# A change to a kernel

A Trainium2 kernel in raw Bass. Each change is traced through the code before it is run; then its result is given, and at the end why.

## The inputs

From the reference program:

~~~python
D_MODEL = 1024
BATCH = 1
SEQ = 256
DEPTH = 2
CTX_LEN = 256
GRID_W = 64
EPS = 1e-6
BR_WIDTH = D_MODEL // 2
N_BRANCH = 3
DA_SUB = 64
DA_VDIM = 2 * DA_SUB
DA_HEADS = BR_WIDTH // DA_VDIM
DA_QK = DA_HEADS * 2 * DA_SUB
BLOCK_Q = 128
ROPE_BASE = 10000.0
ROPE_NF = DA_SUB // 4
HY_WIDTH = BR_WIDTH
HY_SHORT = 3
HY_BANDS = 16
HY_EMB = 1 + 2 * HY_BANDS
HY_HIDDEN = 64
HY_TARGET = 1e-2
HY_FAST_DECAY = 0.3
HY_SLOW_DECAY = 1.5
HY_MIN_DECAY = math.log(HY_TARGET) / HY_SLOW_DECAY
HY_MAX_DECAY = math.log(HY_TARGET) / HY_FAST_DECAY
GM_WIDTH = BR_WIDTH
GM_GROUPS = 8
GM_CHUNK = 128
COL_K = 0
COL_V = COL_K + DA_QK
COL_Q = COL_V + BR_WIDTH
COL_GA = COL_Q + DA_QK
COL_HY = COL_GA + BR_WIDTH
COL_GB = COL_HY + 3 * HY_WIDTH
COL_GM = COL_GB + BR_WIDTH
COL_GC = COL_GM + 2 * GM_WIDTH
COL_MG = COL_GC + BR_WIDTH
COL_END = COL_MG + N_BRANCH * D_MODEL
DEPTH_2 = 1
HEAD_DIM = 64
ROPE_DIM = HEAD_DIM // 4
ROPE_THETA = 500000.0
NORM_EPS = 1e-6
ATTN_SCALE = HEAD_DIM ** -0.5
def setup_inputs(seed=0):
    out = dict(first_inputs(seed))
    for name, value in second_inputs(seed + 1).items():
        if name != "x":
            out[name + "_2"] = value
    return out
def setup_inputs(seed=0):
    import zlib
    import numpy as np
    out = dict(_drawn_inputs(seed))
    spreads = {}
    factors = {'ada_b': 2.77,
     'da_lambda': 6.628,
     'da_subln': 5.5,
     'hy_short_b': 3.892,
     'gm_ln_g': 8.0,
     'gm_ln_b': 8.0,
     'gm_bs': 3.044,
     'nsa_q_gain_2': 6.534,
     'nsa_kc_gain_2': 8.0,
     'nsa_ks_gain_2': 8.0,
     'nsa_kw_gain_2': 8.0,
     'nsa_pe_k_2': 8.0,
     'nsa_pe_v_2': 3.997,
     'moba_q_gain_2': 6.482,
     'moba_k_gain_2': 7.4,
     'g_ple_2': 3.849}
    for name, (base, spread) in spreads.items():
        noise = np.random.default_rng([zlib.crc32(name.encode()), seed]).standard_normal(out[name].shape)
        drawn = base * np.exp(spread * noise) if base else spread * noise
        out[name] = __import__('jax').numpy.asarray(drawn.astype(out[name].dtype))
    for name, factor in factors.items():
        out[name] = (out[name] * factor).astype(out[name].dtype)
    return out
~~~

## The kernel

This version passes the check below. Parts that the changes do not touch are left out, as marked.

~~~python
import math
from contextlib import ExitStack, contextmanager
import numpy as np
import concourse.bass as bass
from concourse import mybir
F32 = mybir.dt.float32
F32R = mybir.dt.float32r
I32 = mybir.dt.int32
ACT = mybir.ActivationFunctionType
ALU = mybir.AluOpType
AXX = mybir.AxisListType.X
P = 128
D = 1024
KT = D // P
TOK = 256
ALL = 2 * TOK
BR = 512
BT = BR // P
# ... lines 19 to 26 left out
NCMP = 15
NEG = -1e30
# ... lines 29 to 32 left out
def pi_parts():
    parts, rest = [], TWO_PI
    for _ in range(3):
        scale = 2.0 ** (8 - math.ceil(math.log2(rest)))
# ... lines 37 to 40 left out
class Count:
    def __init__(self, sem):
        self.sem, self.off, self.sym = sem, 0, None
    def value(self, k=0):
        v = self.off + k
        return v if self.sym is None else self.sym + v
class Line:
    def __init__(self, eng, sem):
        self.eng, self.count = eng, Count(sem)
    def mark(self, ins):
        ins.then_inc(self.count.sem, 1)
        self.count.off += 1
        return (self.count, self.count.value())
    def wait(self, *marks):
        for m in marks:
            if m is not None:
                self.eng.wait_ge(m[0].sem, m[1])
    def last(self):
        return (self.count, self.count.value())
    def settle(self):
        self.eng.wait_ge(self.count.sem, self.count.value())
class SquareSum:
    def __init__(self, p, n, tiles=KT):
        self.p, self.n, self.tiles, self.k = p, n, tiles, 0
        self.late, self.read = None, [None, None]
    def add(self, src, *waits, mark=None):
        p, k = self.p, self.k
        p.act.wait(self.read[k % 2], *waits)
        a = (mark or p.act.mark)(p.nc.scalar.activation(p.tmp[:, k % 2, 0:self.n], src, ACT.Square))
        self.flush()
        self.late = (k, a)
        self.k += 1
    def flush(self):
        if self.late:
            p, (k, a) = self.p, self.late
            p.pe.wait(a)
            self.read[k % 2] = p.pe.mark(p.nc.tensor.matmul(p.M[0][:, 0:self.n], p.mean_all, p.tmp[:, k % 2, 0:self.n], start=(k == 0), stop=(k == self.tiles - 1)))
            self.late = None
# ... lines 79 to 82 left out
class Program:
    def __init__(self, nc, ctx, ins, out):
        self.nc, self.ctx, self.ins, self.out = nc, ctx, ins, out
        self.act = Line(nc.scalar, self.sem("act"))
        self.dve = Line(nc.vector, self.sem("dve"))
        self.pe = Line(nc.tensor, self.sem("pe"))
        self.hi = Count(self.sem("tile_hi"))
        self.lo = Count(self.sem("tile_lo"))
        self.used = Count(self.sem("tile_used"))
        self.free = Count(self.sem("bank_free"))
        self.arrived = [self.sem(f"tile_arrived{r}") for r in range(RAW)]
        self.split_at = 0
        self.sym_tile = None
        self.loads = {}
        self.fillers = []
        self.ready = None
        self.G = [ctx.enter_context(nc.psum_tensor(f"gemm_bank{i}", [P, 512], F32)) for i in range(4)]
        self.M = [ctx.enter_context(nc.psum_tensor(f"misc_bank{i}", [P, 512], F32)) for i in range(4)]
        sb = self.sb
        self.raw = sb("raw", [P, RAW, 1024])
        self.whi = sb("whi", [P, SPLIT, 1024], F32R)
        self.wlo = sb("wlo", [P, SPLIT, 1024], F32R)
        self.x = sb("x", [P, KT, ALL])
        self.hhi = sb("hhi", [P, KT, ALL], F32R)
        self.hlo = sb("hlo", [P, KT, ALL], F32R)
# ... lines 108 to 114 stand in the diff
        self.stat = sb("stat", [P, 40])
        self.hy_rs = sb("hy_rs", [P, BT])
    def sem(self, name):
        return self.ctx.enter_context(self.nc.semaphore(name))
    def sb(self, name, shape, dt=F32):
        return self.ctx.enter_context(self.nc.sbuf_tensor(name, shape, dt))
    def load(self, name, dst=None, src=None, dt=F32, eng=None):
        src = self.ins[name] if src is None else src
        if dst is None:
            dst = self.sb(name + "_sb", list(src.shape), dt)[:]
        s = self.sem("in_" + name)
        (eng or self.nc.scalar).dma_start(dst, src).then_inc(s, 16)
        self.loads[name] = (dst, s)
        return dst
    def need(self, line, *names):
        for n in names:
            line.eng.wait_ge(self.loads[n][1], 16)
    @contextmanager
    def roll(self, n, **step):
# ... lines 134 to 152 left out
    def fill(self, n=1):
        while n and self.fillers:
            self.fillers.pop(0)()
            n -= 1
    def stream(self):
        sp, w, s_lo = self.nc.sync, self.ins["stream"], self.lo.sem
# ... lines 159 to 168 left out
    def split(self):
# ... lines 170 to 174 left out
        turn = self.plus(t - r) if self.sym_tile is not None else t - r
        act.wait_ge(self.arrived[r], turn * (16 // RAW) + 16)
        if t >= SPLIT:
            act.wait_ge(self.used.sem, self.plus(t - SPLIT + 1))
        act.activation(self.whi[:, s, :], self.raw[:, r, :], ACT.Copy).then_inc(self.hi.sem, 1)
        dve.wait_ge(self.hi.sem, self.plus(t + 1))
        dve.tensor_tensor(self.wlo[:, s, :], self.raw[:, r, :], self.whi[:, s, :].bitcast(F32), ALU.subtract).then_inc(self.lo.sem, 1)
    def tile(self, products):
        self.split()
        t = self.used.off
        self.nc.tensor.wait_ge(self.lo.sem, self.plus(t + 1))
        s = t % SPLIT
        last = products(self.whi[:, s, :], self.wlo[:, s, :])
# ... lines 188 to 190 left out
    def bank(self):
        e = self.free.off
        if e >= 4:
            self.nc.tensor.wait_ge(self.free.sem, self.free.value(-3))
        return self.G[e % 4]
    def release(self, ins):
        ins.then_inc(self.free.sem, 1)
        self.free.off += 1
        return (self.free, self.free.value())
    def three(self, out, w_hi, w_lo, r_hi, r_lo, first, last):
        mm = self.nc.tensor.matmul
        mm(out, w_lo, r_hi, start=first, stop=False)
        mm(out, w_hi, r_lo, start=False, stop=False)
        return mm(out, w_hi, r_hi, start=False, stop=last)
    def feature_tile(self, n, rhs=None, col=0, nk=KT, bank=None):
        r_hi, r_lo = rhs or (self.hhi, self.hlo)
        def products(hi, lo):
            for k in range(nk):
                if self.ready:
                    self.pe.wait(self.ready[k])
                c = slice(col + k * P, col + (k + 1) * P)
                m = self.three(bank[:, 0:n], hi[:, c], lo[:, c], r_hi[:, k, 0:n], r_lo[:, k, 0:n], k == 0, k == nk - 1)
            self.ready = None
            return m
        return products
    def token_gemm(self, ntt, evacuate, width=512):
        banks = []
        def one(g):
            def run():
# ... lines 220 to 223 left out
                def products(hi, lo):
# ... lines 225 to 238 left out
    def feature_gemm(self, tiles, n, evacuate):
        def one(j):
            def run():
                b = self.bank()
                u = self.tile(self.feature_tile(n, bank=b))
                self.release(evacuate(j, b, u))
            return run
        return [one(j) for j in range(tiles)]
    def halves(self, hi, lo, src, scale=1.0, waits=()):
        self.act.wait(*waits)
        a = self.act.mark(self.nc.scalar.activation(hi, src, ACT.Copy, scale=scale))
        self.dve.wait(a)
        return self.dve.mark(self.nc.vector.scalar_tensor_tensor(lo, src, scale, hi.bitcast(F32), ALU.mult, ALU.subtract))
    def rsqrt(self, dst, src, mark, bias=None):
        p = dst.shape[0]
        self.act.wait(mark)
        a = self.act.mark(self.nc.scalar.activation(dst, src, ACT.Sqrt, bias=(self.eps if bias is None else bias)[0:p, :]))
        self.dve.wait(a)
        return self.dve.mark(self.nc.vector.reciprocal(dst, dst))
    def sine(self, dst, arg, tmp, mark, p, big=False, shift=0.0):
# ... lines 259 to 280 left out
        self.ident = self.loads["ident"][0]
        self.ones = self.sb("ones", [P, 1])[:]
        self.eps = self.sb("eps", [P, 1])[:]
        self.zero = self.sb("zero", [P, 1])[:]
# ... lines 285 to 305 left out
        th = self.sb("c_tanh", [P, KT, 2])[:]
# ... lines 307 to 314 left out
        self.A = self.sb("modA", [P, KT, 2])
    def modulation_gemm(self, l, rows):
        nc, act, pe, dve = self.nc, self.act, self.pe, self.dve
        banks = []
# ... lines 319 to 328 left out
                def products(hi, lo):
                    for j in range(2):
                        m = self.three(banks[j][0:2, :], self.chi[:, k, :], self.clo[:, k, :], hi[:, j * 512:(j + 1) * 512], lo[:, j * 512:(j + 1) * 512], k == 0, k == KT - 1)
                    return m
# ... lines 333 to 367 left out
        marks, ready = [None] * KT, []
# ... lines 369 to 394 left out
        self.ready = ready
# ... lines 396 to 407 left out
        src = self.loads["lambda"][0]
# ... lines 409 to 434 left out
        st = self.stat
# ... lines 436 to 522 left out
        scaled = {}
# ... lines 524 to 544 left out
        hid = self.tmp[0:64, 0, 0:TOK]
        arg = self.tmp[0:64, 0, TOK:ALL]
        k = self.tmp[0:64, 1, 0:TOK]
        src = z
# ... lines 549 to 559 left out
        for c, dst in ((0, f), (1, b)):
# ... lines 561 to 570 left out
        sq = self.arena[:, 4:8, :]
# ... lines 572 to 585 left out
        for part, src, dst in ((0, s, self.kre), (1, d, self.kim)):
# ... lines 587 to 682 left out
        freed = [None] * 4
# ... lines 684 to 703 left out
        with self.roll(branches, tile=12, bank=8, act=8, dve=8) as i:
# ... lines 705 to 743 left out
def gate_tile(p, n, slot, yt, j):
# ... lines 745 to 748 left out
    th = p.tmp[:, 3 + j % 2, 0:n]
# ... lines 750 to 756 left out
    hi, lo = p.arena_r[:, slot, 0:n], p.arena_r[:, slot + 4, 0:n]
# ... lines 758 to 760 left out
def rotary_tables(p, mark):
# ... lines 762 to 767 left out
    for slot, shift in ((6, math.pi / 2), (7, 0.0)):
        arg, k, dst = p.tmp[:, 1, 0:TOK], p.tmp[:, 0, 0:TOK], p.x[:, slot, TOK:ALL]
        dve.mark(v.tensor_copy(k, p.loads["pos"][0]))
        dve.settle()
        dve.mark(v.tensor_scalar(arg, k, p.loads["inv_freq"][0], None, ALU.mult))
# ... lines 773 to 778 left out
def block1_layer(p, l, x_mark, sums):
    nc, v, dve, act, pe = p.nc, p.nc.vector, p.dve, p.act, p.pe
    last = l == DEPTH - 1
# ... lines 782 to 808 left out
    rope = p.loads["rope"][0]
# ... lines 810 to 828 left out
    nc.gpsimd.wait_ge(b_mark[0].sem, b_mark[1])
# ... lines 830 to 845 left out
    with p.roll(2, tile=4, bank=4, act=8, dve=8) as i:
        for j in range(4):
            gate_tile(p, n, i * 8 + (8 + j), p.y[:, i * 4 + (4 + j), 0:n], j)
    pe.wait((p.free, p.free.value()))
    def gated(i):
        return (lambda k: arenaR[:, i * 8 + k, 0:n]), (lambda k: arenaR[:, i * 8 + (4 + k), 0:n])
# ... lines 852 to 857 left out
    p.ready = [p.halves(p.hhi[:, k, 0:n], p.hlo[:, k, 0:n], p.y[:, k, 0:n], 0.5) for k in range(KT)]
# ... lines 859 to 878 left out
def second_norm(p, gain, sums):
    v = p.nc.vector
    p.need(p.dve, gain)
# ... lines 882 to 921 stand in the diff
    pool.wait_ge(x_mark[0].sem, x_mark[1])
    p.load("head_spread", p.shared[0:32, 0:1792].rearrange("p (a n) -> p a n", a=14), eng=pool)
    p.load("ck_w2", p.shared[:, 1792:1920].rearrange("p (a n) -> p a n", a=2), eng=pool)
# ... lines 925 to 946 stand in the diff
        act.mark(nc.scalar.activation(VS[:, j, 0:256], b[:, 0:256], ACT.Copy))
# ... lines 948 to 1106 stand in the diff
        u = p.tile(p.feature_tile(TOK, bank=b))
        dve.wait(u)
        sums.add(p.x[:, o, 0:TOK], p.release(v.tensor_tensor(p.x[:, o, 0:TOK], p.x[:, o, 0:TOK], b[:, 0:TOK], ALU.add)))
    h = second_norm(p, "g_ffn", sums)
    ah = R[:, 0:11, :].rearrange("p a (b t) -> p (a b) t", t=TOK)
    al = R[:, 11:22, :].rearrange("p a (b t) -> p (a b) t", t=TOK)
    def ffn_pair(f):
# ... lines 1114 to 1118 left out
        act.eng.wait_ge(p.free.sem, p.free.value(-1))
        th = p.tmp[:, e % 2, 0:TOK]
# ... lines 1121 to 1133 left out
    with p.roll(5, tile=8, bank=4, act=8, dve=8) as i:
        for j in range(4):
            ffn_pair(i * 4 + (2 + j))
    last = (p.free, p.free.value())
    pe.wait(last)
    out_banks = p.G + p.M
    def down(k, first, final):
        def products(hi, lo):
            for o in range(KT):
                c = slice(o * P, (o + 1) * P)
                m = p.three(out_banks[o][:, 0:TOK], hi[:, c], lo[:, c], ah[:, k, :], al[:, k, :], first, final)
            return m
# ... lines 1146 to 1148 left out
    with p.roll(4, tile=4) as i:
# ... lines 1150 to 1154 left out
    act.wait((p.free, p.free.value()))
# ... lines 1156 to 1172 left out
    dve.wait((p.free, p.free.value()))
    outs = []
    for g in range(2):
        def products(hi, lo):
            for o in range(4):
                for k in range(2):
                    c = slice((o * 2 + k) * P, (o * 2 + k + 1) * P)
                    t = slice(k * TOK, (k + 1) * TOK)
                    m = p.three(p.M[o][:, 0:TOK], hi[:, c], lo[:, c], ph[:, t], pl[:, t], k == 0, k == 1)
            return m
# ... lines 1183 to 1190 left out
        pe.wait(d)
        nc.sync.wait_ge(outs[-1][0].sem, outs[-1][1])
        nc.sync.dma_start(p.out[:, 4 * g:4 * g + 4, :], p.x[:, 4 * g:4 * g + 4, 0:TOK]).then_inc(p.stored, 16)
    nc.sync.wait_ge(p.stored, 32)
# ... lines 1195 to 1201 stand in the diff
        p = Program(nc, ctx, ins, out)
        p.stored = p.sem("stored")
        p.load("cond")
        p.load("ident")
# ... lines 1206 to 1213 left out
        for _ in range(AHEAD):
# ... lines 1215 to 1229 left out
        for l in range(DEPTH):
            gated, n = block1_layer(p, l, x_mark, sums)
# ... lines 1232 to 1237 left out
def _columns(w):
    k, n = w.shape
    return w.reshape(k // P, P, n // P, P).transpose(2, 1, 0, 3).reshape(n // P, P, k)
# ... lines 1241 to 1247 left out
def _layout(i):
    tiles = []
    def merged(ws, gates):
        for w, g in zip(ws, gates):
            b, s = _columns(w), _columns(g)
            for pair in range(4):
                tiles.append(np.concatenate([b[2 * pair], b[2 * pair + 1]], axis=1)[None])
                tiles.append(s[2 * pair:2 * pair + 2])
    def ada(l):
        tiles.append(i["ada_w"][l].reshape(KT, P, 3, 1024).transpose(2, 0, 1, 3).reshape(24, P, 1024))
    for l in range(DEPTH):
# ... lines 1259 to 1270 left out
        for g in (3584, 5120):
            tiles.append(_columns(w[:, g:g + 512]))
        merged(list(i["w_branch"][l]), [w[:, 5632 + b * D:5632 + (b + 1) * D] for b in range(3)])
        tiles.append(_columns(i["w_out"][l]))
# ... lines 1275 to 1292 stand in the diff
    tiles.append(np.stack([g, u], axis=1).reshape(2 * FT, P, D))
    tiles.append(i["w_ffn_out_2"][0].reshape(FT, P, D))
    tiles.append(_columns(i["w_ple_gate_2"][0]))
    tiles.append(i["w_ple_proj_2"][0].reshape(2, P, 2, 4, P).transpose(2, 1, 3, 0, 4).reshape(2, P, 1024))
# ... lines 1297 to 1319 left out
    a["head_gain"] = np.stack([np.tile(i[n][0], 2) for n in gains], axis=1)
# ... lines 1321 to 1346 left out
    a["hy_decay"] = np.exp((-lt * deltas).astype(np.float64)).astype(f).reshape(2, P, BR).transpose(1, 0, 2)
    w = 2.0 * math.pi * (np.arange(TOK) + 0.5) / 512.0
    c, s = np.cos(w[None, :] * t[:, None]), -np.sin(w[None, :] * t[:, None])
# ... lines 1350 to 1359 stand in the diff
        for half in range(2):
            hs[half * 64:half * 64 + 64, n, 2 * n + half] = 1.0 / 64
            sp[2 * n + half, n, half * 64:half * 64 + 64] = 1.0
# ... lines 1363 to 1365 left out
def kernel(**inputs):
# ... lines 1367 to 1370 left out
    ins = {n: nc.dram_tensor(f"in_{n}", x.shape, mybir.dt.from_np(x.dtype), kind="ExternalInput").ap() for n, x in arrays.items()}
# ... lines 1372 to 1376 left out
~~~

## The check

Each version is built for the chip and then run in the instruction-level simulator with its race detector on. The run must end, and the outputs must be finite and agree with the reference within bounds. A version can fail by a data race, a semaphore race, a deadlock, NaN or inf, wrong values, a read of memory that it has not written, or a refusal by the build. The simulator fills memory that was never written with NaN and refuses most reads of bytes that still belong to an earlier tile.

## Change 1, to the kernel above

~~~diff
--- before.py
+++ after.py
@@ -108,7 +108,9 @@
         at = nc.sbuf_base
         self.arena = sb("arena", [P, 24, ALL])
         self.arena_r = nc.alloc_sbuf_tensor_at("arena_r", [P, 24, ALL], F32R, offset=at)
+        at = nc.sbuf_base
         self.y = sb("y", [P, 12, ALL])
+        self.y_r = nc.alloc_sbuf_tensor_at("y_r", [P, 12, ALL], F32R, offset=at)
         self.tmp = sb("tmp", [P, 5, ALL])
         self.kre, self.kim = self.y[:, 8:10, :], self.y[:, 10:12, :]
         self.wt = self.y[:, 4:6, :].rearrange("p a (b q) -> p (a b) q", q=TOK)
@@ -882,40 +884,209 @@
     g = p.loads[gain][0]
     m = sums.finish()
     return p.make_h(TOK, lambda k, t: p.dve.mark(v.scalar_tensor_tensor(t, p.x[:, k, 0:TOK], g[:, k:k + 1], p.tmp[:, 2, 0:TOK], ALU.mult, ALU.mult)), None, m)
-def compress(p, z, which, X, xh, xl, hid):
-    nc, v, dve, act, pe = p.nc, p.nc.vector, p.dve, p.act, p.pe
-    pe_t = p.loads[f"pe_{which}"][0]
-    p.need(dve, f"pe_{which}")
-    pair = p.tmp[:, 0, :].rearrange("p (g t) -> p g t", g=2)[:, :, 0:P]
-    for g in range(2):
-        for par in range(2):
-            a = act.mark(nc.scalar.activation(pair[par * 64:par * 64 + 64, g, :], z[g * 64:g * 64 + 64, par::2], ACT.Copy))
-    dve.wait(a)
-    for g in range(2):
-        for jj in range(16):
-            dve.mark(v.tensor_scalar(X[:, jj, g * NCMP:(g + 1) * NCMP], pair[:, g, jj:jj + 8 * (NCMP - 1) + 1:8], pe_t[:, jj:jj + 1], None, ALU.add))
-    dve.settle()
-    m = p.halves(xh[:], xl[:], X, 1.0, (dve.last(),))
-    pe.wait(m)
-    banks = [p.M[1], p.M[2]]
-    for g in range(4):
-        def products(hi, lo):
-            for q in range(4):
-                jj = 4 * g + q
-                for o in range(2):
-                    c = slice(q * 256 + o * P, q * 256 + (o + 1) * P)
-                    r = p.three(banks[o][:, 0:2 * NCMP], hi[:, c], lo[:, c], xh[:, jj, :], xl[:, jj, :], jj == 0, jj == 15)
-            return r
-        u = p.tile(products)
-    act.wait(u)
-    dve.wait(u)
-    th = p.tmp[:, 1, 0:4 * NCMP].rearrange("p (o n) -> p o n", o=2)
-    for o in range(2):
-        a = act.mark(nc.scalar.activation(th[:, o, :], banks[o][:, 0:2 * NCMP], ACT.Tanh, scale=0.5))
-        dve.wait(a)
-        dve.mark(v.scalar_tensor_tensor(th[:, o, :], th[:, o, :], 1.0, banks[o][:, 0:2 * NCMP], ALU.add, ALU.mult))
-    dve.settle()
-    return dve.mark(v.tensor_scalar(hid, th, 0.5, None, ALU.mult))
+class Compress:
+    def __init__(self, p, z, which, X, xh, xl):
+        self.p, self.z, self.which, self.X, self.xh, self.xl = p, z, which, X, xh, xl
+    def prepare(self, *waits):
+        p = self.p
+        nc, v, dve, act = p.nc, p.nc.vector, p.dve, p.act
+        pe_t = p.loads[f"pe_{self.which}"][0]
+        p.need(dve, f"pe_{self.which}")
+        act.wait(*waits)
+        pair = p.tmp[:, 2, 0:2 * P].rearrange("p (g t) -> p g t", g=2)
+        for g in range(2):
+            for par in range(2):
+                a = act.mark(nc.scalar.activation(pair[par * 64:par * 64 + 64, g, :], self.z[g * 64:g * 64 + 64, par::2], ACT.Copy))
+        dve.wait(a, *waits)
+        for g in range(2):
+            for half in range(2):
+                jj = slice(8 * half, 8 * half + 8)
+                blocks = pair[:, g, 8 * half:8 * half + 8 * NCMP].rearrange("p (n b) -> p b n", b=8)
+                dve.mark(v.tensor_tensor(self.X[:, jj, g * NCMP:(g + 1) * NCMP], blocks, pe_t[:, jj].unsqueeze(2).broadcast_to([P, 8, NCMP]), ALU.add))
+        dve.settle()
+        self.ready = p.halves(self.xh[:], self.xl[:], self.X, 1.0, (dve.last(),))
+    def products(self):
+        p = self.p
+        b = p.bank()
+        p.pe.wait(self.ready)
+        for g in range(4):
+            def products(hi, lo):
+                for q in range(4):
+                    jj, c = 4 * g + q, slice(q * 256, (q + 1) * 256)
+                    r = p.three(b[0:2 * NCMP, 0:256], self.xh[:, jj, :], self.xl[:, jj, :], hi[:, c], lo[:, c], jj == 0, jj == 15)
+                return r
+            u = p.tile(products)
+        self.used = u
+        self.rows = p.tmp[0:2 * NCMP, 3, 0:256]
+        p.act.wait(u)
+        linear = p.tmp[0:2 * NCMP, 3, 256:512]
+        p.act.mark(p.nc.scalar.activation(self.rows, b[0:2 * NCMP, 0:256], ACT.Tanh, scale=0.5))
+        a = p.release(p.nc.scalar.activation(linear, b[0:2 * NCMP, 0:256], ACT.Copy))
+        p.dve.wait(a, p.act.last())
+        self.silu = p.dve.mark(p.nc.vector.scalar_tensor_tensor(self.rows, self.rows, 1.0, linear, ALU.add, ALU.mult))
+    def turn(self, hid):
+        p = self.p
+        b = p.bank()
+        p.pe.wait(self.silu)
+        for o in range(2):
+            t = p.nc.tensor.transpose(b[:, o * 2 * NCMP:(o + 1) * 2 * NCMP], self.rows[:, o * P:(o + 1) * P], p.ident[0:2 * NCMP, 0:2 * NCMP])
+        self.turned = p.pe.mark(t)
+        p.act.wait(self.turned)
+        return p.release(p.nc.scalar.activation(hid, b[:, 0:4 * NCMP].rearrange("p (o n) -> p o n", o=2), ACT.Copy, scale=0.5))
+class HeadTiles:
+    SLOTS = [0, 1, 2, 3, 6, 7] + list(range(8, 16))
+    def __init__(self, p, Z, cos, sin):
+        self.p, self.Z, self.cos, self.sin = p, Z, cos, sin
+        self.late, self.n, self.read = None, 0, [None, None]
+        self.sq = p.tmp[:, 0, :].rearrange("p (b t) -> p b t", b=2)
+        self.rot = p.tmp[:, 1, :].rearrange("p (b t) -> p b t", b=2)
+        self.done = {}
+    def tile(self):
+        p, n = self.p, self.n
+        act, L = p.nc.scalar, p.loads
+        b = p.bank()
+        u = p.tile(p.feature_tile(TOK, bank=b))
+        z = self.Z[:, self.SLOTS[n], :]
+        p.act.wait(u, self.read[n % 2])
+        a = p.act.mark(act.activation(z, b[:, 0:TOK], ACT.Identity, bias=p.zero, scale=L["head_gain"][0][:, n:n + 1]))
+        r = p.release(act.activation(self.sq[:, n % 2, :], b[:, 0:TOK], ACT.Square))
+        self.flush()
+        self.late = (n, z, a, r)
+        self.n += 1
+    def flush(self):
+        if not self.late:
+            return
+        p, (n, z, a, r) = self.p, self.late
+        nc, v, L = p.nc, p.nc.vector, p.loads
+        self.late = None
+        turned = p.M[2 + n % 2]
+        p.pe.wait(a, r, self.done.get(n - 2))
+        self.read[n % 2] = p.pe.mark(nc.tensor.matmul(p.M[0][0:32, 0:TOK], L["head_sum"][0][:, n, :], self.sq[:, n % 2, :], start=(n == 0), stop=(n == 13)))
+        q = p.pe.mark(nc.tensor.matmul(turned[:, 0:TOK], L["perm2"][0], z, start=True, stop=True))
+        p.dve.wait(q)
+        p.dve.mark(v.tensor_tensor(self.rot[:, n % 2, :], turned[:, 0:TOK], self.sin, ALU.mult))
+        p.dve.mark(v.tensor_tensor(z, z, self.cos, ALU.mult))
+        p.dve.settle()
+        self.done[n] = p.dve.mark(v.tensor_tensor(z, z, self.rot[:, n % 2, :], ALU.add))
+    def spread(self, hr):
+        p = self.p
+        for m, n in enumerate((4, 5, 10, 11, 12, 13)):
+            z = self.Z[:, self.SLOTS[n], :]
+            s = p.M[2 + m % 2]
+            p.pe.wait(self.done[n - 2] if m < 2 else self.done[("k", m - 2)])
+            q = p.pe.mark(p.nc.tensor.matmul(s[:, 0:TOK], p.loads["head_spread"][0][:, n, :], hr, start=True, stop=True))
+            p.dve.wait(q)
+            p.dve.settle()
+            self.done[("k", m)] = p.dve.mark(p.nc.vector.tensor_tensor(z, z, s[:, 0:TOK], ALU.mult))
+            p.fill()
+class Attention:
+    def __init__(self, p, Z, kcT, vc, VM, VS, factor, gates, cmp_add, YN, YM, ident_r, tri_r):
+        self.p, self.Z, self.kcT, self.vc, self.VM, self.VS = p, Z, kcT, vc, VM, VS
+        self.factor, self.gates, self.cmp_add, self.YN, self.YM = factor, gates, cmp_add, YN, YM
+        self.ident_r, self.tri_r = ident_r, tri_r
+        self.steps = [(i, j, ab) for i in range(2) for j in range(4) for ab in range(2)]
+        a = p.arena
+        self.E = [a[:, 12 + ab, :].rearrange("p (b t) -> p b t", t=TOK) for ab in range(2)]
+        self.E2 = a[:, 14, :].rearrange("p (b t) -> p b t", t=TOK)
+        self.PT = [a[:, 15 + ab, :].rearrange("p (b k q) -> p b k q", b=2, k=2) for ab in range(2)]
+        self.PT2 = a[:, 17, :].rearrange("p (b k q) -> p b k q", b=2, k=2)
+        self.PTc = p.y[0:NCMP, 11, 0:2 * P].rearrange("p (b q) -> p b q", b=2)
+        self.Ec = p.y[:, 11, 2 * P:2 * P + 32].rearrange("p (b n) -> p b n", b=2)
+        self.diag = [p.x[:, 0:3, TOK + ab * P:TOK + ab * P + P] for ab in range(2)]
+        self.stat = [p.stat[:, 12 * ab:12 * ab + 12] for ab in range(2)]
+        self.scored, self.exped, self.scaled, self.turned, self.copied, self.out, self.freed = ({} for _ in range(7))
+    def scores(self, s):
+        i, j, ab = self.steps[s]
+        p, mm = self.p, self.p.nc.tensor.matmul
+        A, B = p.M[2 * ab], p.M[2 * ab + 1]
+        nk = P * (i + 1)
+        r, q_, own = slice(ab * 64, ab * 64 + 64), slice(i * P, (i + 1) * P), slice(i * P, nk)
+        p.pe.wait(self.freed.get(s - 2))
+        for kind, (qt, kt) in enumerate(((j, 6), (j, 7), (8 + j, 12 + j))):
+            bank, c = (A, kind * nk) if kind < 2 else (B, 0)
+            mm(bank[:, c:c + nk], self.Z[r, qt, q_], self.Z[r, kt, 0:nk], start=True, stop=False)
+            mm(bank[:, c + i * P:c + nk], self.ident_r, self.tri_r, start=False, stop=True)
+        mm(B[:, TOK:TOK + NCMP], self.Z[r, j, q_], self.kcT[r, 0, 0:NCMP], start=True, stop=False)
+        self.scored[s] = p.pe.mark(mm(B[:, TOK:TOK + NCMP], p.ident, self.cmp_add[:, i, :], start=False, stop=True))
+    def maxima(self, s):
+        i, j, ab = self.steps[s]
+        p, v, dve = self.p, self.p.nc.vector, self.p.dve
+        A, B, st, nk = p.M[2 * ab], p.M[2 * ab + 1], self.stat[ab], P * (i + 1)
+        dve.wait(self.scored[s])
+        dve.settle()
+        dve.mark(v.tensor_reduce(st[:, 0:2], A[:, 0:2 * nk].rearrange("p (b n) -> p b n", b=2), AXX, ALU.max, negate=True))
+        dve.mark(v.tensor_reduce(st[:, 2:3], B[:, 0:nk], AXX, ALU.max, negate=True))
+        dve.mark(v.tensor_reduce(st[:, 3:4], B[:, TOK:TOK + NCMP], AXX, ALU.max, negate=True))
+        dve.settle()
+        self.scored[s] = dve.mark(v.tensor_tensor(st[:, 0:4], st[:, 0:4], self.factor[:, i, j, ab, :], ALU.mult))
+    def exponentials(self, s):
+        i, j, ab = self.steps[s]
+        p, act = self.p, self.p.act
+        A, B, st, nk = p.M[2 * ab], p.M[2 * ab + 1], self.stat[ab], P * (i + 1)
+        act.wait(self.scored[s], self.turned.get(s - 2))
+        for c, (dst, src) in enumerate(((self.E[ab][:, 0, 0:nk], A[:, 0:nk]), (self.E[ab][:, 1, 0:nk], A[:, nk:2 * nk]),
+                                        (self.E2[:, ab, 0:nk], B[:, 0:nk]), (self.Ec[:, ab, 0:NCMP], B[:, TOK:TOK + NCMP]))):
+            self.exped[s] = act.mark(p.nc.scalar.activation(dst, src, ACT.Exp, bias=st[:, c:c + 1], scale=self.factor[:, i, j, ab, c:c + 1], accum_out=st[:, 4 + c:5 + c]))
+    def weights(self, s):
+        i, j, ab = self.steps[s]
+        p, v, dve, st = self.p, self.p.nc.vector, self.p.dve, self.stat[ab]
+        dve.wait(self.exped[s])
+        dve.mark(v.tensor_scalar(st[:, 4:8], st[:, 4:8], 1e-30, None, ALU.max))
+        dve.settle()
+        dve.mark(v.reciprocal(st[:, 8:12], st[:, 4:8]))
+        dve.settle()
+        dve.mark(v.tensor_tensor(st[:, 8:12], st[:, 8:12], self.gates[:, i, j, ab, :], ALU.mult))
+        dve.settle()
+        dve.mark(v.tensor_tensor(self.diag[ab], p.ident.unsqueeze(1).broadcast_to([P, 3, P]), st[:, 8:11].unsqueeze(2).broadcast_to([P, 3, P]), ALU.mult))
+        self.scaled[s] = dve.mark(v.tensor_scalar(self.Ec[:, ab, 0:NCMP], self.Ec[:, ab, 0:NCMP], st[:, 11:12], None, ALU.mult))
+    def turn(self, s):
+        i, j, ab = self.steps[s]
+        p, mm = self.p, self.p.nc.tensor.matmul
+        A, B = p.M[2 * ab], p.M[2 * ab + 1]
+        p.pe.wait(self.scaled[s])
+        for kind, (bank, src) in enumerate(((A, self.E[ab][:, 0, :]), (A, self.E[ab][:, 1, :]), (B, self.E2[:, ab, :]))):
+            for kt in range(i + 1):
+                c = (kind % 2) * TOK + kt * P
+                mm(bank[:, c:c + P], src[:, kt * P:(kt + 1) * P], self.diag[ab][:, kind, :], start=True, stop=True)
+        self.turned[s] = p.pe.mark(p.nc.tensor.transpose(B[0:NCMP, TOK:TOK + P], self.Ec[:, ab, 0:NCMP], p.ident))
+        p.act.wait(self.turned[s], self.out.get(s - 2))
+        p.dve.wait(self.turned[s])
+        act = p.nc.scalar.activation
+        n = i + 1
+        p.act.mark(act(self.PT[ab][:, :, 0:n, :], A[:, :].rearrange("p (b k q) -> p b k q", b=2, k=2)[:, :, 0:n, :], ACT.Copy))
+        a = p.act.mark(act(self.PT2[:, ab, 0:n, :], B[:, 0:TOK].rearrange("p (k q) -> p k q", k=2)[:, 0:n, :], ACT.Copy))
+        d = p.dve.mark(p.nc.vector.tensor_copy(self.PTc[:, ab, :], B[0:NCMP, TOK:TOK + P]))
+        self.copied[s] = (a, d)
+    def values(self, s):
+        i, j, ab = self.steps[s]
+        p, mm = self.p, self.p.nc.tensor.matmul
+        A, B, o, q_ = p.M[2 * ab], p.M[2 * ab + 1], slice(ab * 64, ab * 64 + 64), slice(i * P, (i + 1) * P)
+        hd = (2 * j + ab) * 64
+        p.pe.wait(*self.copied[s])
+        mm(A[o, 0:P], self.vc[0:NCMP, o], self.PTc[:, ab, :], start=True, stop=False)
+        for kind in range(2):
+            for kt in range(i + 1):
+                mm(A[o, 0:P], self.VS[:, kt, kind * P + ab * 64:kind * P + ab * 64 + 64], self.PT[ab][:, kind, kt, :], start=False, stop=(kind == 1 and kt == i))
+        for kt in range(i + 1):
+            m = mm(B[o, 0:P], self.VM[:, kt, hd:hd + 64], self.PT2[:, ab, kt, :], start=(kt == 0), stop=(kt == i))
+        self.out[s] = p.pe.mark(m)
+        p.dve.wait(self.out[s])
+        p.dve.mark(p.nc.vector.tensor_copy(self.YN[o, j, q_], A[o, 0:P]))
+        self.freed[s] = p.dve.mark(p.nc.vector.tensor_copy(self.YM[o, j, q_], B[o, 0:P]))
+    def run(self):
+        n = len(self.steps)
+        for s in range(n + 1):
+            if s < n:
+                self.scores(s)
+            if s:
+                self.weights(s - 1)
+            if s < n:
+                self.maxima(s)
+                self.exponentials(s)
+            if s:
+                self.turn(s - 1)
+                self.p.fill()
+                self.values(s - 1)
 def block2(p, x_mark, sums):
     nc, v, dve, act, pe = p.nc, p.nc.vector, p.dve, p.act, p.pe
     pool = nc.gpsimd
@@ -925,22 +1096,66 @@
     p.load("cv_w2", p.shared[:, 1920:2048].rearrange("p (a n) -> p a n", a=2), eng=pool)
     p.load("ple", p.y[:, 8, :], eng=pool)
     L = {k: m[0] for k, m in p.loads.items()}
-    p.need(dve, "head_gain", "causal", "cmp_add", "cmp_keep")
-    p.need(pe, "perm2", "head_sum", "head_spread", "block_mean", "ck_w2", "cv_w2")
+    p.need(act, "head_gain", "causal")
+    p.need(dve, "head_gain", "cmp_any")
+    p.need(pe, "perm2", "head_sum", "head_spread", "block_mean", "ck_w2", "cv_w2", "cmp_add")
     cos, sin, trig_mark = p.trig
     dve.wait(x_mark, trig_mark)
     act.wait(x_mark)
     h = second_norm(p, "g_mix", sums)
+    ident_r, tri_r = p.y_r[:, 9, 0:P], p.y_r[:, 9, P:2 * P]
+    act.mark(nc.scalar.activation(ident_r, p.ident, ACT.Copy))
+    act.mark(nc.scalar.activation(tri_r, L["causal"], ACT.Copy))
     Z = p.arena[:, 0:8, :].rearrange("p a (b t) -> p (a b) t", t=TOK)
-    pe.wait(h)
-    p.ready = None
-    with p.roll(4, tile=4, bank=4) as i:
-        for j in range(4):
-            b = p.bank()
-            u = p.tile(p.feature_tile(TOK, bank=b))
-            act.wait(u)
-            p.release(nc.scalar.activation(Z[:, i * 4 + j, :], b[:, 0:TOK], ACT.Copy))
-    z_mark = (p.free, p.free.value())
+    for z in (4, 5):
+        b = p.bank()
+        u = p.tile(p.feature_tile(TOK, bank=b))
+        act.wait(u)
+        p.release(nc.scalar.activation(Z[:, z, :], b[:, 0:TOK], ACT.Copy))
+        z_mark = (p.free, p.free.value())
+    X = p.y[:, 10, 0:32 * NCMP].rearrange("p (a n) -> p a n", a=16)
+    xh, xl = p.sb("cmp_xh", [P, 16, 2 * NCMP], F32R), p.sb("cmp_xl", [P, 16, 2 * NCMP], F32R)
+    hid = p.sb("cmp_hid", [P, 2, 2 * NCMP])[:]
+    heads = HeadTiles(p, Z, cos, sin)
+    ck, cv = Compress(p, Z[:, 4, :], "k", X, xh, xl), Compress(p, Z[:, 5, :], "v", X, xh, xl)
+    b = p.M[1]
+    ck.prepare(z_mark)
+    for _ in range(3):
+        heads.tile()
+    ck.products()
+    cv.prepare(ck.used)
+    for _ in range(2):
+        heads.tile()
+    m = ck.turn(hid)
+    heads.tile()
+    pe.wait(m)
+    kcT = p.sb("kc_t", [P, 2, 16])[:]
+    kc, kc_r = kcT[:, 0, 0:NCMP], kcT[:, 1, 0:NCMP]
+    for g in range(2):
+        for o in range(2):
+            q = nc.tensor.matmul(b[g * 64:g * 64 + 64, 0:NCMP], L["ck_w2"][:, o, :], hid[:, o, g * NCMP:(g + 1) * NCMP], start=(o == 0), stop=(o == 1))
+        q = pe.mark(q)
+    act.wait(q)
+    act.mark(nc.scalar.activation(kc, b[:, 0:NCMP], ACT.Copy))
+    kc_sq = act.mark(nc.scalar.activation(kc_r, b[:, 0:NCMP], ACT.Square))
+    cv.products()
+    for _ in range(2):
+        heads.tile()
+    pe.wait(kc_sq)
+    kc_sum = pe.mark(nc.tensor.matmul(b[:, 0:NCMP], L["block_mean"], kc_r, start=True, stop=True))
+    m = cv.turn(hid)
+    heads.tile()
+    pe.wait(m)
+    vc = p.sb("vc", [16, P])[:]
+    for g in range(2):
+        for o in range(2):
+            q = nc.tensor.matmul(b[0:NCMP, P + g * 64:P + g * 64 + 64], hid[:, o, g * NCMP:(g + 1) * NCMP], L["cv_w2"][:, o, :], start=(o == 0), stop=(o == 1))
+    q = pe.mark(q)
+    act.wait(q)
+    vc_mark = act.mark(nc.scalar.activation(vc[0:NCMP, :], b[0:NCMP, P:2 * P], ACT.Copy))
+    for _ in range(5):
+        heads.tile()
+    heads.flush()
     VM, VS = p.arena[:, 8:10, :], p.arena[:, 10:12, :]
     gate = p.sb("gate2", [P, 2, 24])[:]
     def values_gates(j, b):
@@ -948,159 +1163,89 @@
         return nc.scalar.activation(gate[:, j, :], b[:, 256:280], ACT.Tanh, scale=0.5)
     p.fillers += p.token_gemm(2, lambda j, b: nc.scalar.activation(VM[:, j, :], b[:, :], ACT.Copy))
     p.fillers += p.token_gemm(2, values_gates, 280)
-    p.fill(8)
-    a = (p.free, p.free.value())
+    sel = [p.arena[:, 18 + n // 2, (n % 2) * TOK:(n % 2) * TOK + TOK] for n in range(12)] + [p.y[:, n, TOK:ALL] for n in range(4, 8)]
+    def branch_gate(n, b, u):
+        act.wait(u)
+        return nc.scalar.activation(sel[n], b[:, 0:TOK], ACT.Tanh, scale=0.5)
+    p.fillers += p.feature_gemm(16, TOK, branch_gate)
+    hr = p.tmp[0:32, 4, 0:TOK]
+    act.wait(heads.read[1], kc_sum)
+    act.mark(nc.scalar.activation(hr, p.M[0][0:32, 0:TOK], ACT.Sqrt, bias=p.eps[0:32, :]))
+    a = act.mark(nc.scalar.activation(kc_r, b[:, 0:NCMP], ACT.Sqrt, bias=p.eps))
     dve.wait(a)
+    m = dve.mark(v.reciprocal(hr, hr))
+    dve.mark(v.reciprocal(kc_r, kc_r))
+    dve.settle()
+    kc_done = dve.mark(v.scalar_tensor_tensor(kc, kc, L["head_gain"][:, 14:15], kc_r, ALU.mult, ALU.mult))
+    p.fill(2)
+    pe.wait(m, vc_mark)
+    for i in range(2):
+        t = pe.mark(nc.tensor.transpose(b[:, 2 * P + 32 * i:2 * P + 32 * i + 32], hr[:, i * P:(i + 1) * P], p.ident[0:32, 0:32]))
+    factor = p.x[:, 3, TOK:TOK + 64].rearrange("p (i j a c) -> p i j a c", i=2, j=4, a=2)
+    gates = p.x[:, 3, TOK + 64:TOK + 128].rearrange("p (i j a c) -> p i j a c", i=2, j=4, a=2)
+    dve.wait(t)
+    for i in range(2):
+        for c, row in ((0, 0), (1, 0), (2, 12), (3, 0)):
+            rows = b[:, 2 * P + 32 * i + row:2 * P + 32 * i + row + 8].rearrange("p (j a) -> p j a", a=2)
+            f = dve.mark(v.tensor_scalar(factor[:, i, :, :, c], rows, 0.125, None, ALU.mult))
+    pe.wait(f)
+    p.rope(kc, NCMP, cos[:, 31::16], sin[:, 31::16], L["perm2"], kc_done, b, p.tmp[:, 3, :])
+    p.fill(2)
+    heads.spread(hr)
+    g_mark = (p.free, p.free.value())
+    dve.wait(g_mark)
     dve.mark(v.tensor_scalar(gate, gate, 1.0, 0.5, ALU.add, ALU.mult))
-    X = p.y[:, 10, 0:32 * NCMP].rearrange("p (a n) -> p a n", a=16)
-    xh, xl = p.sb("cmp_xh", [P, 16, 2 * NCMP], F32R), p.sb("cmp_xl", [P, 16, 2 * NCMP], F32R)
-    hid = p.sb("cmp_hid", [P, 2, 2 * NCMP])[:]
-    act.wait(z_mark)
-    act.settle()
-    pe.wait(a)
-    m = compress(p, Z[:, 4, :], "k", X, xh, xl, hid)
-    pe.wait(m)
-    kcT = p.sb("kc_t", [P, 2, 16])[:]
-    b = p.M[0]
-    for g in range(2):
-        for o in range(2):
-            q = nc.tensor.matmul(b[g * 64:g * 64 + 64, 0:NCMP], L["ck_w2"][:, o, :], hid[:, o, g * NCMP:(g + 1) * NCMP], start=(o == 0), stop=(o == 1))
-        q = pe.mark(q)
-    act.wait(q)
-    a = act.mark(nc.scalar.activation(kcT[:, 0, 0:NCMP], b[:, 0:NCMP], ACT.Copy))
-    a = act.mark(nc.scalar.activation(kcT[:, 1, 0:NCMP], b[:, 0:NCMP], ACT.Square))
-    pe.wait(a)
-    q = pe.mark(nc.tensor.matmul(b[:, 0:NCMP], L["block_mean"], kcT[:, 1, 0:NCMP], start=True, stop=True))
-    m = p.rsqrt(kcT[:, 1, 0:NCMP], b[:, 0:NCMP], q)
+    dve.mark(v.memset(gates[:, :, :, :, 2], 1.0))
     dve.settle()
-    dve.mark(v.scalar_tensor_tensor(kcT[:, 0, 0:NCMP], kcT[:, 0, 0:NCMP], L["head_gain"][:, 14:15], kcT[:, 1, 0:NCMP], ALU.mult, ALU.mult))
-    p.rope(kcT[:, 0, 0:NCMP], NCMP, cos[:, 31::16], sin[:, 31::16], L["perm2"], dve.last(), b, p.tmp[:, 3, :])
-    act.wait(dve.last())
-    m = compress(p, Z[:, 5, :], "v", X, xh, xl, hid)
-    pe.wait(m)
-    vc = p.sb("vc", [16, P])[:]
-    for g in range(2):
-        for o in range(2):
-            q = nc.tensor.matmul(b[0:NCMP, g * 64:g * 64 + 64], hid[:, o, g * NCMP:(g + 1) * NCMP], L["cv_w2"][:, o, :], start=(o == 0), stop=(o == 1))
-    q = pe.mark(q)
-    act.wait(q)
-    act.mark(nc.scalar.activation(vc[0:NCMP, :], b[0:NCMP, 0:P], ACT.Copy))
-    tiles = [0, 1, 2, 3, 6, 7] + list(range(8, 16))
-    pe.wait(act.last())
-    done = [None, None]
-    for n, zt in enumerate(tiles):
-        act.wait(done[n % 2])
-        a = act.mark(nc.scalar.activation(p.tmp[:, n % 2, 0:TOK], Z[:, zt, :], ACT.Square))
-        pe.wait(a)
-        done[n % 2] = pe.mark(nc.tensor.matmul(b[0:32, 0:TOK], L["head_sum"][:, n, :], p.tmp[:, n % 2, 0:TOK], start=(n == 0), stop=(n == 13)))
-    hr = p.tmp[0:32, 2, 0:TOK]
-    m = p.rsqrt(hr, b[0:32, 0:TOK], done[1])
-    pe.wait(m)
-    dve.settle()
-    last_use = [None] * 4
-    for n, zt in enumerate(tiles):
-        s, r = p.M[1 + n % 2], p.M[0 if n % 2 else 3]
-        pe.wait(last_use[n % 2])
-        q = pe.mark(nc.tensor.matmul(s[:, 0:TOK], L["head_spread"][:, n, :], hr, start=True, stop=True))
-        dve.wait(q)
-        d = dve.mark(v.scalar_tensor_tensor(Z[:, zt, :], Z[:, zt, :], L["head_gain"][:, n:n + 1], s[:, 0:TOK], ALU.mult, ALU.mult))
-        dve.settle()
-        last_use[n % 2] = p.rope(Z[:, zt, :], TOK, cos, sin, L["perm2"], d, r, p.tmp[:, 3 + n % 2, :])
+    by_head = gate.rearrange("p i (a j k) -> p i j a k", a=2, j=4)
+    for i in range(2):
+        for c, k in ((0, 1), (1, 2)):
+            dve.mark(v.tensor_copy(gates[:, i, :, :, c], by_head[:, i, :, :, k]))
+        dve.mark(v.tensor_scalar(gates[:, i, :, :, 3], by_head[:, i, :, :, 0], L["cmp_any"][:, i:i + 1], None, ALU.mult))
     qk = dve.last()
-    Sm = p.arena[:, 12:15, :].rearrange("p a (b t) -> p (a b) t", t=TOK)
-    PT = p.arena[:, 15:18, :].rearrange("p a (b k q) -> p a b k q", b=2, k=2)
-    Sc = p.sb("s_cmp", [P, 2, 16])[:]
-    PTc = p.y[0:16, 11, 0:2 * P].rearrange("p (b q) -> p b q", b=2)
+    pe.wait(qk)
+    act.wait(qk)
     YN = p.y[:, 0:2, :].rearrange("p a (b t) -> p (a b) t", t=TOK)
     YM = p.y[:, 2:4, :].rearrange("p a (b t) -> p (a b) t", t=TOK)
-    st = p.stat
-    banks_read = None
-    for i in range(2):
-        nk = P * (i + 1)
-        q_ = slice(i * P, (i + 1) * P)
-        for j in range(4):
-            pe.wait(qk, banks_read)
-            for ab in range(2):
-                r = slice(ab * 64, ab * 64 + 64)
-                for kind, (qt, kt) in enumerate(((j, 6), (j, 7), (8 + j, 12 + j))):
-                    c = (kind % 2) * nk
-                    nc.tensor.matmul(p.M[2 * ab + kind // 2][:, c:c + nk], Z[r, qt, q_], Z[r, kt, 0:nk], start=True, stop=True)
-                q = nc.tensor.matmul(p.M[2 * ab + 1][:, TOK:TOK + NCMP], Z[r, j, q_], kcT[r, 0, 0:NCMP], start=True, stop=True)
-                q = pe.mark(q)
-            dve.wait(q)
-            mask = L["causal"][:, TOK - nk:TOK].unsqueeze(1).broadcast_to([P, 2, nk])
-            for ab in range(2):
-                two, one = p.M[2 * ab], p.M[2 * ab + 1]
-                dve.mark(v.scalar_tensor_tensor(Sm[:, 3 * ab:3 * ab + 2, 0:nk], two[:, 0:2 * nk].rearrange("p (b n) -> p b n", b=2), 0.125, mask, ALU.mult, ALU.add))
-                dve.mark(v.scalar_tensor_tensor(Sm[:, 3 * ab + 2, 0:nk], one[:, 0:nk], 0.125, L["causal"][:, TOK - nk:TOK], ALU.mult, ALU.add))
-                dve.mark(v.scalar_tensor_tensor(Sc[:, ab, 0:NCMP], one[:, TOK:TOK + NCMP], 0.125, L["cmp_add"][:, i, :], ALU.mult, ALU.add))
-            ckeep = L["cmp_keep"][:, i:i + 1, :].broadcast_to([P, 2, NCMP])
-            dve.settle()
-            dve.mark(v.tensor_reduce(st[:, 0:6], Sm[:, :, 0:nk], AXX, ALU.max, negate=True))
-            d = dve.mark(v.tensor_reduce(st[:, 6:8], Sc[:, :, 0:NCMP], AXX, ALU.max, negate=True))
-            act.wait(d)
-            for r in range(6):
-                act.mark(nc.scalar.activation(Sm[:, r, 0:nk], Sm[:, r, 0:nk], ACT.Exp, bias=st[:, r:r + 1], accum_out=st[:, 8 + r:9 + r]))
-            for ab in range(2):
-                a = act.mark(nc.scalar.activation(Sc[:, ab, 0:NCMP], Sc[:, ab, 0:NCMP], ACT.Exp, bias=st[:, 6 + ab:7 + ab]))
-            dve.wait(a)
-            dve.mark(v.tensor_tensor(Sc[:, :, 0:NCMP], Sc[:, :, 0:NCMP], ckeep, ALU.mult))
-            dve.settle()
-            dve.mark(v.tensor_reduce(st[:, 14:16], Sc[:, :, 0:NCMP], AXX, ALU.add))
-            dve.settle()
-            dve.mark(v.tensor_scalar(st[:, 8:16], st[:, 8:16], 1e-30, None, ALU.max))
-            dve.settle()
-            dve.mark(v.reciprocal(st[:, 16:24], st[:, 8:16]))
-            dve.settle()
-            for kind, cols in ((1, slice(16, 20, 3)), (2, slice(17, 21, 3)), (0, slice(22, 24))):
-                c0 = j * 3 + kind
-                dve.mark(v.tensor_tensor(st[:, cols], st[:, cols], gate[:, i, c0:c0 + 13:12], ALU.mult))
-            dve.settle()
-            dve.mark(v.tensor_tensor(Sm[:, :, 0:nk], Sm[:, :, 0:nk], st[:, 16:22].unsqueeze(2).broadcast_to([P, 6, nk]), ALU.mult))
-            d = dve.mark(v.tensor_tensor(Sc[:, :, 0:NCMP], Sc[:, :, 0:NCMP], st[:, 22:24].unsqueeze(2).broadcast_to([P, 2, NCMP]), ALU.mult))
-            pe.wait(d)
-            for kind in range(3):
-                for ab in range(2):
-                    for kt in range(i + 1):
-                        c = (ab * 2 + kt) * P
-                        nc.tensor.transpose(p.M[kind][:, c:c + P], Sm[:, 3 * ab + kind, kt * P:(kt + 1) * P], p.ident)
-            for ab in range(2):
-                q = nc.tensor.transpose(p.M[3][0:NCMP, ab * P:(ab + 1) * P], Sc[:, ab, 0:NCMP], p.ident)
-            q = pe.mark(q)
-            act.wait(q)
-            dve.wait(q)
-            for kind in range(3):
-                a = act.mark(nc.scalar.activation(PT[:, kind, :, 0:i + 1, :], p.M[kind][:, :].rearrange("p (b k q) -> p b k q", b=2, k=2)[:, :, 0:i + 1, :], ACT.Copy))
-            d = dve.mark(v.tensor_copy(PTc[0:NCMP, :, :], p.M[3][0:NCMP, 0:2 * P].rearrange("p (b q) -> p b q", b=2)))
-            pe.wait(a, d)
-            for ab in range(2):
-                o = slice(ab * 64, ab * 64 + 64)
-                for kind in range(2):
-                    for kt in range(i + 1):
-                        nc.tensor.matmul(p.M[0][o, 0:P], VS[:, kt, kind * P + ab * 64:kind * P + ab * 64 + 64], PT[:, kind, ab, kt, :], start=(kind == 0 and kt == 0), stop=False)
-                nc.tensor.matmul(p.M[0][o, 0:P], vc[0:NCMP, o], PTc[0:NCMP, ab, :], start=False, stop=True)
-                for kt in range(i + 1):
-                    hd = 2 * j + ab
-                    q = nc.tensor.matmul(p.M[1][o, 0:P], VM[:, kt, hd * 64:hd * 64 + 64], PT[:, 2, ab, kt, :], start=(kt == 0), stop=(kt == i))
-            q = pe.mark(q)
-            dve.wait(q)
-            dve.mark(v.tensor_copy(YN[:, j, q_], p.M[0][:, 0:P]))
-            banks_read = dve.mark(v.tensor_copy(YM[:, j, q_], p.M[1][:, 0:P]))
-    act.wait(banks_read)
+    att = Attention(p, Z, kcT, vc, VM, VS, factor, gates, L["cmp_add"], YN, YM, ident_r, tri_r)
+    att.run()
+    assert not p.fillers
+    last = att.freed[15]
+    act.wait(last)
     dve.settle()
     R = p.arena_r
+    both = []
     for br, Y in enumerate((YN, YM)):
-        for k in range(BT):
-            m = p.halves(R[:, br * 8 + k, 0:TOK], R[:, br * 8 + 4 + k, 0:TOK], Y[:, k, :])
-    pe.wait(m)
-    dve.wait(m)
-    def gated(i):
-        return (lambda k: R[:, i * 8 + k, 0:TOK]), (lambda k: R[:, i * 8 + (4 + k), 0:TOK])
-    m = p.merge(2, TOK, gated)
-    act.wait(m)
-    dve.wait(m)
-    p.ready = [p.halves(p.hhi[:, k, 0:TOK], p.hlo[:, k, 0:TOK], p.y[:, k, 0:TOK], 0.5) for k in range(KT)]
-    pe.wait(m)
+        both.append([p.halves(R[:, br * 8 + k, 0:TOK], R[:, br * 8 + 4 + k, 0:TOK], Y[:, k, :]) for k in range(BT)])
+    dve.wait((p.free, p.free.value()))
+    acc = p.arena[:, 0:8, TOK:ALL]
+    ready = []
+    for pair in range(4):
+        for br in range(2):
+            banks = [p.bank()]
+            p.nc.tensor.wait_ge(p.free.sem, p.free.value(-2))
+            banks.append(p.G[(p.free.off + 1) % 4])
+            def terms(hi, lo):
+                for o in range(2):
+                    for k in range(BT):
+                        if pair == 0:
+                            pe.wait(both[br][k])
+                        c = slice((o * BT + k) * P, (o * BT + k + 1) * P)
+                        m = p.three(banks[o][:, 0:TOK], hi[:, c], lo[:, c], R[:, br * 8 + k, 0:TOK], R[:, br * 8 + 4 + k, 0:TOK], k == 0, k == BT - 1)
+                return m
+            u = p.tile(terms)
+            dve.wait(u)
+            for o in range(2):
+                n = 2 * pair + o
+                dst = p.tmp[:, o, 0:TOK] if br else acc[:, n, :]
+                p.release(v.scalar_tensor_tensor(dst, sel[br * 8 + n], 1.0, banks[o][:, 0:TOK], ALU.add, ALU.mult))
+        dve.wait((p.free, p.free.value()))
+        for o in range(2):
+            n = 2 * pair + o
+            d = dve.mark(v.tensor_tensor(acc[:, n, :], acc[:, n, :], p.tmp[:, o, 0:TOK], ALU.add))
+            dve.settle()
+            ready.append(p.halves(p.hhi[:, n, 0:TOK], p.hlo[:, n, 0:TOK], acc[:, n, :], 0.5, (d,)))
+    p.ready = ready
     sums = SquareSum(p, TOK)
     for o in range(KT):
         b = p.bank()
@@ -1195,7 +1340,7 @@
 SMALL = ["norm_pre0", "norm_post0", "ada_b0", "norm_pre1", "norm_post1", "ada_b1", "lambda",
          "rope", "perm1", "subln0", "subln1", "hy_z"] + \
     [f"hy_{n}{l}" for l in range(2) for n in ("w1", "b1", "w2", "b2", "freq", "sw", "bias")] + \
-    ["inv_freq", "head_gain", "causal", "cmp_add", "cmp_keep", "perm2", "head_sum",
+    ["inv_freq", "head_gain", "causal", "cmp_add", "cmp_any", "perm2", "head_sum",
      "block_mean", "pe_k", "pe_v", "g_mix", "g_ffn", "g_ple"]
 def program(nc, ins, out):
     with ExitStack() as ctx:
@@ -1275,18 +1420,18 @@
     w = i["w_in_2"][0]
     order = [h for j in range(4) for h in (j, 4 + j)]
     heads = np.concatenate([np.arange(h * 64, h * 64 + 64) for h in order])
-    tiles.append(_columns(w[:, heads]))
-    for c in (512, 640, 768, 1024):
+    for c in (512, 640):
         tiles.append(_columns(w[:, c:c + P]))
-    tiles.append(_columns(w[:, 1304:1816]))
-    tiles.append(_columns(w[:, 1816:2328]))
+    qk = np.concatenate([_columns(w[:, heads])] + [_columns(w[:, a:b]) for a, b in ((768, 896), (1024, 1152), (1304, 1816), (1816, 2328))])
+    ck, cv = (i[n][0].reshape(4, 4, P, 256).transpose(0, 2, 1, 3).reshape(4, P, 1024) for n in ("nsa_ck_w1_2", "nsa_cv_w1_2"))
+    tiles += [qk[0:3], ck, qk[3:6], cv, qk[6:14]]
     tiles.append(_rows(w[:, 2328:2840]))
     vsg = np.zeros((D, 512), w.dtype)
     vsg[:, 0:128], vsg[:, 128:256], vsg[:, 256:280] = w[:, 896:1024], w[:, 1152:1280], w[:, 1280:1304]
     tiles.append(_rows(vsg))
-    for n in ("nsa_ck_w1_2", "nsa_cv_w1_2"):
-        tiles.append(i[n][0].reshape(4, 4, P, 256).transpose(0, 2, 1, 3).reshape(4, P, 1024))
-    merged([i["w_up_nsa_2"][0][heads], i["w_up_moba_2"][0]], [w[:, 2840:3864], w[:, 3864:4888]])
+    tiles.append(_columns(w[:, 2840:4888]))
+    ups = [_columns(u).reshape(4, 2, P, BR).transpose(0, 2, 1, 3).reshape(4, P, 1024) for u in (i["w_up_nsa_2"][0][heads], i["w_up_moba_2"][0])]
+    tiles.append(np.stack(ups, axis=1).reshape(8, P, 1024))
     tiles.append(_columns(i["w_out_2"][0]))
     f = i["w_ffn_in_2"][0]
     g, u = _columns(f[:, :D_FF]), _columns(f[:, D_FF:])
@@ -1350,10 +1495,10 @@
     a["dft"] = np.concatenate([c, s], axis=1).astype(f).reshape(2, P, 512).transpose(1, 0, 2)
     a["idft"] = (np.concatenate([c.T, s.T], axis=0) / TOK).astype(f).reshape(4, P, TOK).transpose(1, 0, 2)
     q, k = np.arange(P)[:, None], np.arange(P)[None, :]
-    a["causal"] = np.concatenate([np.zeros((P, P), f), np.where(k <= q, 0.0, NEG).astype(f)], axis=1)
+    a["causal"] = np.where(k <= q, 0.0, NEG).astype(f)
     end = np.arange(NCMP) * 16 + 31
     keep = (end[None, None, :] <= (np.arange(P)[:, None, None] + P * np.arange(2)[None, :, None]))
-    a["cmp_keep"], a["cmp_add"] = keep.astype(f), np.where(keep, 0.0, NEG).astype(f)
+    a["cmp_any"], a["cmp_add"] = keep[:, :, 0].astype(f), np.where(keep, 0.0, NEG).astype(f)
     hs = np.zeros((P, 14, 32), f)
     sp = np.zeros((32, 14, P), f)
     for n in range(14):
~~~

### Trace

1. Inventory, hunk by hunk.
- `y_r`: an F32R alias at `y`'s base.
- `Compress`: pair in `tmp` slot 2, rows in slot 3, `X` in `y` slot 10, one G bank per product group and one per turn.
- `HeadTiles`: `tmp` slots 0 and 1, M[0] for sums, M[2]/M[3] for rotation, `Z` slots.
- `Attention`: banks A=M[2ab] and B=M[2ab+1], arena 12..17, `y` slot 11, `x[:, 0:4, TOK:]`, `stat[0:24]`.
- `block2`: M[1] for the compressed keys and values, `sel` gates in arena 18..23 and `y` 4..7, and a new two-branch merge.
- Host: tile order, `cmp_any`, square `causal`.

2. Does `y_r` take space or overlap live data? It starts at the `sbuf_base` where `y` then starts, so it adds no bytes. `ident_r`/`tri_r` fill slot 9 columns 0:256. Slot 8 is `ple`, 10 is `X`, 11 is `PTc`/`Ec`; YN/YM use 0..3 and `sel` uses 4..7 from TOK. These are disjoint. Both aliases are written by ACT as F32R before PE reads them under that name.

3. Tile order. Code: 2 (z 4,5), 3 heads, 4 ck, 2+1 heads, 4 cv, 2+1+5 heads. Host: 512 and 640, `qk[0:3]`, ck, `qk[3:6]`, cv, `qk[6:14]`. These agree. Then 4+4 token tiles, 16 gates and 8 ups packed pair-major then branch. Total is 2+14+8+8+16+8=56. The old total is 16+8+8+24=56, so later ring positions are unchanged.

4. Fillers: 8+16=24. Pops: 2+2, six in `spread`, sixteen offered in `run`. Ten are gone before attention, covering all eight value and gate fillers; the other fourteen empty inside `run`. The assert holds. `g_mark` is taken after those ten, DVE waits it, and `pe.wait(qk)` gives PE the same order for VM/VS.

5. Banks. Releases: 2+14+4+4+16+16=56, a multiple of 4. In the merge, `bank()` waits value(-3) and the second bank value(-2), exactly the release four places earlier for each. ACT releases until attention ends; DVE releases only after `dve.wait((p.free, ...))`, so no increment can stand in for another.

6. Compress. Old index jj+8n; new 8·half+b+8n with n to 14, last element 8+7+112=127. It fits. Second use: `cv.prepare(ck.used)` holds ACT and DVE until PE has read `xh`/`xl`. Output is `b[0:30, 0:256]`, stationary width 30. Rows are transposed to [128, 30] twice and scaled 0.5. `hid` is rewritten only after `turned`, which follows the PE reads of the first `hid`.

7. HeadTiles trips. n=0: ACT writes z and sq[0]; flush does nothing. n=1: flush(0) starts the M[0] group. n=2: ACT waits read[0]. n=7: flush(6) waits done[4] for M[2]. Final flush n=13 stops the group. DVE multiplies z only after `dve.wait(q)` and settles before the add. In `spread`, m=0 waits only done[2] although M[2] was last read for n=12. Is that a race? `pe.wait(f)` came earlier, and f is a later DVE count than done[13]. The order is present.

8. M[1]. The kc matmuls come first, Copy and Square read them, `pe.wait(kc_sq)` precedes `kc_sum`, and vc goes to columns 128..255. Its start flag clears bits, not the kc_sum data, as the Trainium skill's PSUM page states. ACT's Sqrt is waited through m before the transposes into columns 256..319. DVE's factor reads finish before rope through `pe.wait(f)`.

9. Arithmetic. Queries stay unnormalised; `factor` is 0.125 times rows 2j+a, or 12+2j+a for the second kind of query, matching SLOTS. Keys n=4,5,10..13 are normalised. Gates (a j k) match the old offsets j*3+kind+12a.

10. Fully masked compressed rows: scores equal -1e30, bias is the rounded product of 1e30 and factor. The separately rounded product gives zero and exp 1, and `cmp_any` clears it. The Trainium skill's ScalarE page describes one fused rounding, which could leave a residue near 1e22 and make inf times 0. Which arithmetic the simulator uses is not shown, so this remains a risk rather than a finding.

11. PSUM flags in `scores`: each start clears bits of a finished group, and the mask matmul follows its own start directly, so it adds. `values` opens A with vc and then adds VS; B is separate. The row tiles of ab=0 and ab=1 use different banks.

12. Attention, s=0: PE scores into M[0], M[1]; DVE maxima; ACT exponentials. s=1 uses M[2], M[3] while weights(0), turn(0) and values(0) run. s=2 waits freed[0]. E reuse waits turned(s-2), PT waits out(s-2), and PTc on DVE waits out(s-2). `diag` reuse is covered because DVE waited turned(s-2). At s=16 only the tail of step 15 runs. Every DVE chain through `st` has a settle.

13. In `turn`, ACT copies A, then `B[:, 0:TOK]`; DVE copies `B[0:NCMP, TOK:TOK + P]` after the same `turned` mark. Can they overlap? Nothing orders them, and quadrant 0 of B is shared. The Trainium skill's PSUM page counts read against read as a collision on silicon. DVE's short copy starts with ACT's long copy of A (M[0] or M[2]), so it usually ends before ACT reaches B, unless fewer elements or a late DVE shift it. The bytes are disjoint and neither access writes PSUM; whether the detector charges such a pair is not shown. This is the largest exposure.

14. Merge. R takes arena 0..15 columns 0:256, `acc` takes 0..7 columns 256:512, and `sel` starts at 18. All old readers ended before `att.freed[15]`. The acc add waits both releases. `hhi` halves wait d, which follows all feature-tile reads. The 0.5 factor is applied once.

15. Weighing: layout, counters, reuse waits and flags close. What stays open is the unordered ACT/DVE read pair in bank B (a possible B) and fused rounding on masked rows (a possible E). Neither is certain from the printed lines. The riskiest new write is the reuse of M[0]/M[1] by `scores(s)`, closed by `p.pe.wait(self.freed.get(s - 2))`. The forecast is a pass.

Verdict before the run: it passes the check (chance of passing: 66 in 100).

### Result

The version produced NaN or inf.

~~~text
NonfiniteError: dt.float32@misc_bank1_set+256:[[512, 128], [1, 15]]_acted has 210 nonfinite elements, 10.9375%
~~~

## Why change 1 failed

Another version passed the same check. Against the failing version:

~~~diff
--- before.py
+++ after.py
@@ -1050,19 +1050,17 @@
                 mm(bank[:, c:c + P], src[:, kt * P:(kt + 1) * P], self.diag[ab][:, kind, :], start=True, stop=True)
         self.turned[s] = p.pe.mark(p.nc.tensor.transpose(B[0:NCMP, TOK:TOK + P], self.Ec[:, ab, 0:NCMP], p.ident))
         p.act.wait(self.turned[s], self.out.get(s - 2))
-        p.dve.wait(self.turned[s])
         act = p.nc.scalar.activation
         n = i + 1
         p.act.mark(act(self.PT[ab][:, :, 0:n, :], A[:, :].rearrange("p (b k q) -> p b k q", b=2, k=2)[:, :, 0:n, :], ACT.Copy))
-        a = p.act.mark(act(self.PT2[:, ab, 0:n, :], B[:, 0:TOK].rearrange("p (k q) -> p k q", k=2)[:, 0:n, :], ACT.Copy))
-        d = p.dve.mark(p.nc.vector.tensor_copy(self.PTc[:, ab, :], B[0:NCMP, TOK:TOK + P]))
-        self.copied[s] = (a, d)
+        p.act.mark(act(self.PT2[:, ab, 0:n, :], B[:, 0:TOK].rearrange("p (k q) -> p k q", k=2)[:, 0:n, :], ACT.Copy))
+        self.copied[s] = p.act.mark(act(self.PTc[:, ab, :], B[0:NCMP, TOK:TOK + P], ACT.Copy))
     def values(self, s):
         i, j, ab = self.steps[s]
         p, mm = self.p, self.p.nc.tensor.matmul
         A, B, o, q_ = p.M[2 * ab], p.M[2 * ab + 1], slice(ab * 64, ab * 64 + 64), slice(i * P, (i + 1) * P)
         hd = (2 * j + ab) * 64
-        p.pe.wait(*self.copied[s])
+        p.pe.wait(self.copied[s])
         mm(A[o, 0:P], self.vc[0:NCMP, o], self.PTc[:, ab, :], start=True, stop=False)
         for kind in range(2):
             for kt in range(i + 1):
@@ -1498,7 +1496,7 @@
     a["causal"] = np.where(k <= q, 0.0, NEG).astype(f)
     end = np.arange(NCMP) * 16 + 31
     keep = (end[None, None, :] <= (np.arange(P)[:, None, None] + P * np.arange(2)[None, :, None]))
-    a["cmp_any"], a["cmp_add"] = keep[:, :, 0].astype(f), np.where(keep, 0.0, NEG).astype(f)
+    a["cmp_any"], a["cmp_add"] = keep[:, :, 0].astype(f), np.where(keep | ~keep[:, :, 0:1], 0.0, NEG).astype(f)
     hs = np.zeros((P, 14, 32), f)
     sp = np.zeros((32, 14, P), f)
     for n in range(14):
~~~

The message names a [128, 15] activation output whose source is `misc_bank1` at column 256. That is `B[:, TOK:TOK + NCMP]` for ab=0, so the instruction is the compressed `ACT.Exp` in `exponentials`. The step is likely i=0, where queries 0 to 30 keep no block.

There the old `cmp_add` is -1e30 in all fifteen columns, which swallows the score. `maxima` turns the negated maximum into a bias of fl(1e30·factor). The activation then forms factor·(-1e30) + bias.

Rule, from the ScalarE skill page: scale and bias apply as one fused multiply-add with a single rounding. The rounding error of the bias therefore survives. It is up to about 5e21 when the product is near 1e29, and its sign varies by row. A positive residue gives exp = inf and a negative one gives 0. The count fits: 210 = 14·15, that is 14 of the 31 masked rows, and 210/1920 = 10.9375%.

`cmp_any` comes too late, because `weights` would already form inf·0 = NaN.

The repair `np.where(keep | ~keep[:, :, 0:1], 0.0, NEG)` leaves empty rows unmasked, so their scores are ordinary and `cmp_any` zeroes them by a real product. This is a cure. A chip would be harmed too, since the page measured the fused form on trn2 (this kernel not run there).

The trace in hindsight. Step 10 reached the cause and then let it go. It took "the separately rounded product gives zero" as a live alternative and called the simulator's arithmetic unknown, although it had just cited the page's single rounding. That page settles the chip. The remaining work was to apply it to `bias=st[:, c:c + 1], scale=self.factor[...]` for a row whose `cmp_add` is all NEG. About half of the 31 rows can then be expected to get a positive residue, so the overflow was near certain.

The removed code shows the contrast. It scaled by 0.125 on the vector engine into `Sc`, took the maximum of `Sc` itself, and used Exp without a scale, so the difference was exactly zero before `ckeep`.

Step 13 ranked the ACT/DVE read pair in bank B as the largest exposure. The PSUM page does make it a hazard on a chip, but the message does not report it. The passing version no longer has that pair. Step 15 weighed step 10 as merely possible, which was too weak.

To carry over. When a change moves a softmax scale into the activation and computes the bias separately, work a fully masked row through the fused multiply-add: with a mask of -1e30 the bias rounding alone can overflow exp, and a later multiply by zero does not undo it.
